# A change to a kernel

A Trainium2 kernel in raw Bass. Each change is traced through the code before it is run; then its result is given, and at the end why.

## The inputs

From the reference program:

~~~python
D_MODEL = 1024
BATCH = 1
SEQ = 256
DEPTH = 1
DEC_BATCH = 1
DEC_SEQ = 1024
PAST_LEN = 256
GRID_W = 64
ROPE_THETA = 10000.0
NORM_EPS = 1e-6
MLA_HEADS = 4
QK_NOPE = 128
QK_ROPE = 64
V_HEAD = 128
Q_LORA = 384
KV_LORA = 256
MLA_WIDTH = MLA_HEADS * V_HEAD
SSM_HEADS = 8
SSM_HEAD_DIM = 64
SSM_WIDTH = SSM_HEADS * SSM_HEAD_DIM
SSM_GROUPS = 2
D_STATE = 128
D_CONV = 3
CHUNK = 128
CONV_DIM = SSM_WIDTH + 2 * SSM_GROUPS * D_STATE
MIX_WIDTH = MLA_WIDTH + SSM_WIDTH
IN_WIDTH = Q_LORA + KV_LORA + QK_ROPE + SSM_WIDTH + CONV_DIM + 2 * SSM_HEADS
D_FF = -(-8 * D_MODEL // (3 * 256)) * 256
Q_BLOCK = 128
kernel_name = "hybrid_mla_ssd_prefix_dit_step"
_drawn_inputs = setup_inputs
def setup_inputs(seed: int = 0) -> dict:
    key = jax.random.key(seed)
    ks = iter(jax.random.split(key, 32))
    nrm = lambda shape, s=1.0: jax.random.normal(next(ks), shape, jnp.float32) * s
    gain = lambda shape: 1.0 + 0.1 * jax.random.normal(next(ks), shape, jnp.float32)
    u = jax.random.uniform(next(ks), (DEPTH, 2, SSM_HEADS), jnp.float32)
    dt0 = jnp.exp(u * (math.log(0.1) - math.log(0.001)) + math.log(0.001))
    dt_bias = dt0 + jnp.log(-jnp.expm1(-dt0))
    a_log = jnp.log(jax.random.uniform(next(ks), (DEPTH, 2, SSM_HEADS), jnp.float32, 1.0, 16.0))
    return {
        "x_prompt": nrm((BATCH, SEQ, D_MODEL)),
        "x_sample": nrm((DEC_BATCH, DEC_SEQ, D_MODEL)),
        "cache_ckv": nrm((DEC_BATCH, DEPTH, PAST_LEN, KV_LORA)),
        "cache_krope": nrm((DEC_BATCH, DEPTH, PAST_LEN, QK_ROPE)),
        "state_ssm": nrm((DEC_BATCH, DEPTH, 2, SSM_HEADS, SSM_HEAD_DIM, D_STATE), 0.1),
        "c": nrm((DEC_BATCH, D_MODEL)),
        "c_ctx": nrm((D_MODEL,)),
        "w_mod": nrm((DEPTH, D_MODEL, 6 * D_MODEL), D_MODEL ** -0.5),
        "b_mod": nrm((DEPTH, 6 * D_MODEL), 0.01),
        "g_pre_mix": gain((DEPTH, D_MODEL)),
        "g_post_mix": gain((DEPTH, D_MODEL)),
        "w_in": nrm((DEPTH, D_MODEL, IN_WIDTH), D_MODEL ** -0.5),
        "g_q": gain((DEPTH, Q_LORA)),
        "w_uq": nrm((DEPTH, Q_LORA, MLA_HEADS * (QK_NOPE + QK_ROPE)), Q_LORA ** -0.5),
        "g_kv": gain((DEPTH, KV_LORA)),
        "w_ukv": nrm((DEPTH, KV_LORA, MLA_HEADS * (QK_NOPE + V_HEAD)), KV_LORA ** -0.5),
        "conv_w": nrm((DEPTH, D_CONV, CONV_DIM), D_CONV ** -0.5),
        "conv_b": nrm((DEPTH, CONV_DIM), 0.01),
        "dt_bias": dt_bias,
        "a_log": a_log,
        "d_skip": gain((DEPTH, SSM_HEADS)),
        "g_ssm_out": gain((DEPTH, SSM_WIDTH)),
        "w_out": nrm((DEPTH, MIX_WIDTH, D_MODEL), MIX_WIDTH ** -0.5),
        "g_pre_ffn": gain((DEPTH, D_MODEL)),
        "g_post_ffn": gain((DEPTH, D_MODEL)),
        "w_gate": nrm((DEPTH, D_MODEL, D_FF), D_MODEL ** -0.5),
        "w_up": nrm((DEPTH, D_MODEL, D_FF), D_MODEL ** -0.5),
        "w_down": nrm((DEPTH, D_FF, D_MODEL), D_FF ** -0.5),
    }
def setup_inputs(seed=0):
    import zlib
    import numpy as np
    out = dict(_drawn_inputs(seed))
    spreads = {}
    factors = {'cache_ckv': 5.022,
     'cache_krope': 8.0,
     'b_mod': 3.304,
     'g_q': 8.0,
     'conv_b': 4.158,
     'd_skip': 22.349,
     'state_ssm': 53.891}
    for name, (base, spread) in spreads.items():
        noise = np.random.default_rng([zlib.crc32(name.encode()), seed]).standard_normal(out[name].shape)
        drawn = base * np.exp(spread * noise) if base else spread * noise
        out[name] = __import__('jax').numpy.asarray(drawn.astype(out[name].dtype))
    for name, factor in factors.items():
        out[name] = (out[name] * factor).astype(out[name].dtype)
    return out
~~~

## The kernel

This version passes the check below. Parts that the changes do not touch are left out, as marked.

~~~python
import itertools
from contextlib import ExitStack
import concourse.bass as bass
from concourse import mybir
P = 128
F32 = mybir.dt.float32
F32R = mybir.dt.float32r
BF16 = mybir.dt.bfloat16
ALU = mybir.AluOpType
ACT = mybir.ActivationFunctionType
AX_X = mybir.AxisListType.X
D = 1024
KD = D // P
N_LAT, N_PROMPT, N_CACHE = 1024, 256, 256
T = N_LAT + N_PROMPT
NT = T // P
NT_LAT = N_LAT // P
BLOCKS = [(0, 512), (512, 512), (1024, 256)]
EPS = 1e-6
HEADS, NOPE, ROPE, VD = 4, 128, 64, 128
Q_LORA, KV_LORA = 384, 256
KQ, KKV = Q_LORA // P, KV_LORA // P
SCALE = float(NOPE + ROPE) ** -0.5
NKEY = T + N_CACHE
# ... lines 25 to 28 left out
HT, TH, TC, FH = NT // 2, T // 2, T // 4, FT // 2
# ... lines 30 to 45 left out
class Chain:
    def __init__(self, eng, sem):
        self.eng, self.sem, self.n = eng, sem, 0
    def mark(self, ins):
        ins.then_inc(self.sem, 1)
        self.n += 1
    def wait(self, back=0):
        self.eng.wait_ge(self.sem, self.n - back)
    def link(self, ins):
        self.mark(ins)
        self.wait()
class Layer:
    def __init__(self, nc, dram, outs):
        self.nc, self.dram, self.outs, self.sems, self.old, self.home = nc, dram, outs, [], [], {}
# ... lines 60 to 66 stand in the diff
        self.sems.append(self.nc.alloc_semaphore(name=name))
        return self.sems[-1]
    def own_sem(self, name):
        return self.nc.alloc_semaphore(name=name)
# ... lines 71 to 74 left out
    def clear_old(self):
        for s in self.old:
            self.nc.sync.sem_clear(s)
def flat(ap):
    return ap.rearrange("p a b -> p (a b)")
# ... lines 80 to 82 left out
class Turn:
    def __init__(self, L, tag, xn, psX, full, hT_hi, hT_lo, scale_col, shift_col):
        self.L, self.xn, self.psX, self.full = L, xn, psX, full
        self.hi, self.lo, self.a, self.s = hT_hi, hT_lo, scale_col, shift_col
        self.slots, self.banks = full.shape[1], psX.shape[1]
        self.transposed, self.modulated, self.rounded, self.h_ready = (
            L.sem(f"{tag}_{n}") for n in ("transposed", "modulated", "rounded", "h_ready"))
# ... lines 90 to 109 left out
    def dve(self, dve, first, last):
        for n in range(first, last):
# ... lines 112 to 114 left out
            dve.tensor_copy(self.hi[:, k, c0:c0 + w], self.full[:, n % self.slots, :w]).then_inc(self.rounded, 1)
            dve.wait_ge(self.rounded, n + 1)
            dve.tensor_tensor(self.lo[:, k, c0:c0 + w], self.full[:, n % self.slots, :w],
                              self.hi[:, k, c0:c0 + w].bitcast(F32), ALU.subtract).then_inc(self.h_ready, 1)
class NormStage:
    def __init__(self, L, st, tag, xn):
# ... lines 121 to 126 left out
        self.x_loaded = [L.sem(f"{tag}_x_loaded{i}") for i in range(4)]
        self.squared, self.meansq, self.rstd_ready, self.xn_ready, self.const = (
            L.sem(f"{tag}_{n}") for n in ("squared", "meansq", "rstd_ready", "xn_ready", "const"))
# ... lines 130 to 140 left out
    def pool_rstd(self, pool, t):
        pool.wait_ge(self.meansq, t + 1)
        pool.tensor_tensor(self.rstd[:, t:t + 1], self.ms[:, t:t + 1], self.neghalf[:],
                           ALU.pow).then_inc(self.rstd_ready, 1)
    def dve_step(self, dve, t):
# ... lines 146 to 149 left out
        if t >= 1:
            u = t - 1
            dve.wait_ge(self.rstd_ready, u + 1)
            dve.tensor_scalar(self.xn[:, u, :], self.xin[:, u % 4, :], self.rstd[:, u:u + 1], None,
                              ALU.mult).then_inc(self.xn_ready, 1)
class ModStage:
    def __init__(self, L, st, tag, first, last, banks, depth, slots):
        self.L, self.first, self.last, self.banks, self.depth, self.slots = L, first, last, banks, depth, slots
        self.ring = L.sb(st, f"{tag}_wring", [P, depth, KD, MOD_W])
        self.hi, self.lo = (L.sb(st, f"{tag}_w_{n}", [P, slots, KD, MOD_W], F32R) for n in ("hi", "lo"))
# ... lines 160 to 163 left out
        self.loaded = [L.sem(f"{tag}_w_loaded{i}") for i in range(depth)]
        self.row_out = [L.own_sem(f"{tag}_row_out{i}") for i in range(2)]
        self.hi_ready, self.lo_ready, self.product, self.row_ready, self.turned, self.col_ready = (
            L.sem(f"{tag}_{n}") for n in ("w_hi", "w_lo", "product", "row_ready", "turned", "col_ready"))
# ... lines 168 to 171 left out
        return sum(self.is_gate(i) for i in range(self.first, j))
# ... lines 173 to 187 left out
    def dve_lo(self, dve, j):
        i = j - self.first
        dve.wait_ge(self.hi_ready, i + 1)
        dve.tensor_tensor(self.lo[:, i % self.slots, :, :], self.ring[:, i % self.depth, :, :],
                          self.hi[:, i % self.slots, :, :].bitcast(F32), ALU.subtract).then_inc(self.lo_ready, 1)
# ... lines 193 to 239 left out
def phase_norm1(L):
    nc = L.nc
    with ExitStack() as st:
# ... lines 243 to 246 left out
        c_hi, c_lo = (L.sb(st, f"cond_{n}", [P, KD * 2], F32R) for n in ("hi", "lo"))
        c_ld, k_ld, silu, dch = (L.sem(n) for n in ("cond_loaded", "const_loaded", "cond_silu", "n1_dve"))
# ... lines 249 to 254 left out
        def _(sp):
            sp.dma_start(cond[:], L.dram["cond"]).then_inc(c_ld, 16)
            for j in range(NT):
# ... lines 258 to 260 left out
                if j == 0:
                    sp.dma_start(L.cols[:], L.dram["cols"]).then_inc(k_ld, 16)
                    sp.dma_start(L.const[:], L.dram["const"]).then_inc(k_ld, 16)
        @block.gpsimd
        def _(pool):
# ... lines 266 to 269 left out
        def _(act):
# ... lines 271 to 277 left out
        def _(dve):
# ... lines 279 to 299 left out
        def _(pe):
# ... lines 301 to 305 left out
                    pe.wait_ge(k_ld, 32)
                if j >= 1:
                    mod.pe_turn(pe, j - 1)
def split3(pe, out, w_hi, w_lo, x_hi, x_lo, first, last, onto=False):
# ... lines 310 to 315 stand in the diff
    with ExitStack() as st:
        raw = L.sb(st, "win_raw", [P, 2, KD, P])
        w_hi = L.sb(st, "win_hi", [P, 2, KD, P], F32R)
        w_lo = L.sb(st, "win_lo", [P, 2, KD, P], F32R)
        conv = L.sb(st, "conv_acc", [P, T])
        cc = L.sb(st, "cache_in", [P, 2, KV_LORA])
        cr = L.sb(st, "cachek_in", [P, 2, 2, ROPE])
        cst = L.sb(st, "cache_turned", [P, 3, N_CACHE])
# ... lines 324 to 330 left out
        def at(name, home, skip, shape, dt=F32):
            return nc.alloc_sbuf_tensor_at(name, shape, dt, offset=L.home[home] + skip)
        wz_hi, wz_lo = (at(f"wz_{n}", home, 0, [P, KD, SW], F32R) for n, home in (("hi", "m2_wring"), ("lo", "m2_w_hi")))
        in_hi, in_lo = (at(f"chunks_{n}", f"hT_{n}", 0, [P, KD, T]) for n in ("hi", "lo"))
        xw = at("xw", "win_raw", 0, [P, 2, SW])
        tmp = at("s_tmp", "win_raw", 4096, [P, SW])
        st_in = at("st_in", "cache_in", 0, [P, 2, 4, DS])
        pick = at("pick", "win_hi", 0, [66, 2, 16, P], F32R)
        maskb = at("maskb", "conv_acc", 0, [P, 2, 4, P], BF16)
        ddiag = at("ddiag", "conv_acc", 2048, [P, 4, P])
        identb = at("identb", "conv_acc", 4096, [P, P], BF16)
# ... lines 342 to 347 stand in the diff
        yv = at("yv", "m2_w_hi", 6144, [P, 2, SW])
        fin = at("fin", "m2_w_hi", 10240, [P, 2, SW])
        cb = at("cb", "m2_w_hi", 14336, [P, 2, P])
        turn = Turn(L, "n1", L.xn, psP[:, 1, :, :], conv[:, 0:1024].rearrange("p (a n) -> p a n", a=2), L.hT_hi,
                    L.hT_lo, L.scale1, L.mod[:, 0:KD, :])
        loaded = [L.sem(f"win_loaded{i}") for i in range(2)]
        (hi_ready, lo_ready, used, act_read, dve_read, conv_ready, conv_read, dch, ach, mod_done, c_loaded, t_loaded,
         ip_consts, squares, summed, kvn_ready, qn_ready, out_copied) = (L.sem("ip_" + n) for n in (
             "win_hi", "win_lo", "used", "act_read", "dve_read", "conv_ready", "conv_read", "dve", "act", "mod_scale",
             "c_loaded", "t_loaded", "consts", "squares", "summed", "kvn_ready", "qn_ready", "out_copied"))
# ... lines 358 to 371 stand in the diff
        eoff, wgt, cdrow = (L.dtf[:, i, :, :] for i in range(3))
        dt_raw, u2 = L.xbcT[:, 3, :], L.xbcT[:, 5, :]
        feat = L.xbcT[:, 4, :].rearrange("p (i c h) -> p i c h", i=8, h=16)
        v, e, w, lw, cq, t3, dt = (feat[:, i, :, :] for i in range(7))
        da, u, up = e, lw, cq
        rnd = nc.alloc_sbuf_tensor_at("dt_rnd", [P, NT, 16], F32R, offset=L.o_xbc + 4 * T * 4 + 7 * NT * 16 * 4)
# ... lines 378 to 386 left out
        (swapped, dt_copied, dt_turned, dt_pe, dt_act, dt_dve, fch, packed, pack_clear, u_turned, u_read) = (
            L.sem("dt_" + n) for n in ("swapped", "copied", "turned", "pe", "act", "dve", "feats", "packed", "clear",
                                       "u_turned", "u_read"))
        u_stored = L.own_sem("u_stored")
# ... lines 391 to 405 left out
        chunk = lambda c: slice(c * P, (c + 1) * P)
# ... lines 407 to 427 left out
        def _(sp):
            def load(ct):
                if ct >= 2:
                    sp.wait_ge(lo_ready, ct - 1)
                sp.dma_start(raw[:, ct % 2, :, :], L.dram["w_in"][ct]).then_inc(loaded[ct % 2], 16)
# ... lines 433 to 435 left out
            sp.dma_start(table[:], L.dram["rope_table_in"]).then_inc(t_loaded, 16)
            sp.dma_start(fold_in[:], L.dram["fold_in"]).then_inc(t_loaded, 16)
            sp.dma_start(cc[:], L.dram["cache_ckv"][0, 0].rearrange("(a p) n -> p a n", p=P)).then_inc(c_loaded, 16)
            for r in range(2):
                sp.dma_start(cr[:, :, r, :], L.dram["cache_krope"][0, 0].rearrange("(a p) n -> p a n", p=P)
# ... lines 441 to 448 left out
            L.clear_old()
            sp.wait_ge(out_stored, 32)
            sp.wait_ge(cache_stored, 32)
# ... lines 452 to 458 stand in the diff
                        sp.dma_start(L.outs["ssm"][0, 0, d].rearrange("(a h) p n -> (h p) a n", a=4),
# ... lines 460 to 467 stand in the diff
            pool.memset(eps[:], EPS).then_inc(ip_consts, 1)
            for m, (kind, i) in enumerate(SEQUENCE):
                if kind == "kv" and i == 1:
# ... lines 471 to 479 left out
                if kind == "cache":
# ... lines 481 to 483 left out
                    pool.dma_start(L.kr_s[:, T:NKEY], cst[:, 2, :]).then_inc(cache_stored, 16)
                if kind == "sumkv":
                    pool.wait_ge(kvn_ready, 2)
                    pool.dma_start(L.kv_s.rearrange("a p t -> p a t")[:, :, 0:T], L.xbcT[:, 6:8, :]
                                   ).then_inc(kv_stored, 16)
# ... lines 489 to 494 left out
                if kind == "sumq":
                    pool.wait_ge(qn_ready, KQ)
                    pool.dma_start(L.q_s.rearrange("a p t -> p a t"), L.xbcT[:, 3:6, :]).then_inc(q_stored, 16)
                if kind == "fold":
                    pool.wait_ge(act_read, reads(m, False))
                    pool.dma_start(L.kr_s[:, 0:T], L.xbcT[:, 2, :]).then_inc(kr_stored, 16)
            for sem, n in ((u_stored, 2), (kv_stored, 1), (q_stored, 1), (kr_stored, 1), (cache_stored, 2), (out_stored, 2)):
                pool.wait_ge(sem, 16 * n)
# ... lines 503 to 507 left out
            def decay(c):
                if c == NT_LAT - 1:
                    return
                pool.wait_ge(sf_ready, c + 1)
                pool.tensor_tensor(heads(decayed[:]), heads(sf[:, c % 2, :]), across(cdrow[:, c, 0:8], SP_), ALU.mult
                                   ).then_inc(dec_ready, 1)
            def rstd(c):
                pool.wait_ge(squared, c + 1)
                p.link(pool.tensor_scalar(ms[:, c:c + 1], ss[:, c:c + 1], 1.0 / SW, EPS, ALU.mult, ALU.add))
                pool.tensor_tensor(rs[:, c:c + 1], ms[:, c:c + 1], nh[:], ALU.pow).then_inc(rstd_ready, 1)
            def load_u(c):
                if c >= 2:
                    pool.wait_ge(seg_done, c - 1)
                pool.dma_start(pick[64:66, c % 2, :, :], L.u_s[:, :, chunk(c)]).then_inc(u_loaded[c % 2], 16)
# ... lines 522 to 524 left out
            def weigh(c):
                pool.wait_ge(s_mm, NS + c)
                pool.tensor_tensor(heads4(quads(xw[:, 0, :])), heads4(xs(c)), per_head(wgt[:, c, 0:8]), ALU.mult
                                   ).then_inc(xwf_ready, 1)
# ... lines 529 to 538 left out
        def _(act):
            chain = Chain(act, ach)
            def split(ct):
# ... lines 542 to 550 left out
                act.activation(w_hi[:, ct % 2, :, :], raw[:, ct % 2, :, :], ACT.Copy).then_inc(hi_ready, 1)
            def square(src, dst):
                act.activation(L.xbcT[:, dst, :], L.xbcT[:, src, :], ACT.Square).then_inc(squares, 1)
# ... lines 554 to 557 left out
            for m, (kind, i) in enumerate(SEQUENCE):
# ... lines 559 to 562 left out
                src = flat(bank(m))[:, 0:T]
                if kind == "rope":
                    until(act, m)
                    act.wait_ge(turn.h_ready, 24)
                    act.activation(conv[64:128, :], src[0:64, :], ACT.Copy).then_inc(swapped, 1)
                    act.activation(dt_raw[64:80, :], src[64:80, :], ACT.Copy).then_inc(dt_copied, 1)
                if kind == "xbc":
                    n = xbc_order.index(i)
                    act.wait_ge(conv_ready, n + 1)
                    if i >= 6:
                        act.wait_ge(kv_stored, 16)
# ... lines 574 to 576 left out
                    elif i == 2:
                        act.wait_ge(qn_ready, KQ)
                    elif i == 3:
                        act.wait_ge(q_stored, 16)
# ... lines 581 to 686 left out
        def _(dve):
# ... lines 688 to 749 left out
            def take_u(n):
                which, c = U_PIECES[n]
                dve.wait_ge(u_turned, n + 1)
                dst = (u2, L.up2)[which]
# ... lines 754 to 758 left out
            for m, (kind, i) in enumerate(SEQUENCE):
# ... lines 760 to 768 left out
                src = flat(bank(m))
# ... lines 770 to 842 left out
            for i, c in enumerate(steps):
# ... lines 844 to 854 left out
                dst = quads(fin[:, 1, :]) if c == NT_LAT else sb_in(c - 1)
# ... lines 856 to 873 left out
            for c in range(NT):
# ... lines 875 to 886 left out
                else:
                    dve.wait_ge(dec_ready, c + 1 - (c >= NT_LAT))
                    dst = fin[:, 0, :] if c == NT - 1 else sf[:, 1 - c % 2, :]
# ... lines 890 to 902 left out
        def _(pe):
# ... lines 904 to 1004 left out
            def z_tile(i):
# ... lines 1006 to 1011 left out
                else:
                    pe.wait_ge(z_copied, i - 1)
# ... lines 1014 to 1016 left out
                mm.then_inc(z_done, 1)
            def turn_x(i):
                c = down[i]
                if i >= 2:
                    pe.wait_ge(x_copied, 2 * i - 2)
                else:
                    pe.wait_ge(sf_ready, 1)
# ... lines 1024 to 1028 left out
                mm.then_inc(x_turned, 1)
            def contribution(n, c, slot, dst):
                if n < NS:
                    pe.wait_ge(xw_ready, n + 1)
                else:
                    pe.wait_ge(xwf_ready, c + 1)
# ... lines 1035 to 1037 left out
                mm.then_inc(s_mm, 1)
# ... lines 1039 to 1062 left out
            def y_turn(c):
                pe.wait_ge(yn_ready, c + 1)
                for a in range(4):
                    mm = pe.transpose(A[0][:, chunk(a)], yn[:, chunk(a)], L.ident)
                mm.then_inc(y_turned, 1)
            pe.wait_ge(consts, 9)
            pe.wait_ge(ones_set, 1)
            pe.wait_ge(s_ready, NS)
            pe.wait_ge(x_copied, 2 * NT)
            pe.wait_ge(z_copied, NT)
            def scores(c):
                if c >= 1:
                    pe.wait_ge(cb_read, c)
                if c >= 3:
                    pe.wait_ge(mix_ready, c - 2)
# ... lines 1078 to 1083 left out
            for c in range(NT):
                pe.wait_ge(sf_ready, c + 1)
# ... lines 1086 to 1107 left out
                if c >= 1:
                    if c + 1 < NT:
                        pe.wait_ge(cb_read, c + 2)
                    if c >= 2:
                        pe.wait_ge(mix_ready, c - 1)
                    y_turn(c - 1)
            pe.wait_ge(sf_ready, NT + 1)
            for d in range(2):
                for a in range(4):
                    mm = pe.transpose(A[1 + d][:, chunk(a)], fin[:, d, chunk(a)], L.ident)
                mm.then_inc(fin_mm, 1)
            pe.wait_ge(mix_ready, NT - 1)
            y_turn(NT - 1)
def phase_attention(L):
# ... lines 1122 to 1160 stand in the diff
        n_groups = lambda u: sum(len(groups(units[i][1])) for i in range(u))
        width = lambda t: len(key_tiles(t)) * P
        def pieces(u):
            t, base = units[u][1], T * (u % 2)
            if t >= NT_LAT:
                return [(base, N_LAT, N_PROMPT)]
            if base == 0:
                return [(0, 0, 512), (512, 512, 512), (1024, T, N_CACHE)]
            return [(1536, 0, 512), (2048, 512, 512), (1280, T, N_CACHE)]
# ... lines 1170 to 1176 left out
        RING = [3, 4, 1, 0, 2]
# ... lines 1178 to 1183 left out
        n_proj = lambda h: sum(len(projections(i)) for i in range(h))
        n_high = lambda h: n_proj(h) - 3 * h
        def of_kind(h, kind):
            return [(b, n_proj(h) + i, i) for i, (k, b) in enumerate(projections(h)) if k == kind]
        def high_index(h, i):
            return n_high(h) + i - 3
        def operand(kind, b):
            c0, w = stage[kind][b]
            if kind == "v":
                return v_hi[:, c0:c0 + 2, :, :], v_lo[:, c0:c0 + 2, :, :], 512
            if kind == "fold":
                return qr[:, c0:c0 + w], qr[64:128, c0:c0 + w], w
            hi, lo = (kn_hi, kn_lo) if kind == "k" else (q_hi, q_lo)
# ... lines 1197 to 1225 stand in the diff
                    hi, _, w = operand(kind, b)
                    src = psS[:, RING[i % 5], :w]
                    act.wait_ge(proj, n + 1)
                    if kind == "v":
                        src = src.rearrange("p (a h v) -> p a h v", a=2, h=2)
                    act.activation(hi, src, ACT.Copy).then_inc(hi_done, 1)
            def exp(u):
                w, base = width(units[u][1]), T * (u % 2)
                act.wait_ge(nm_ready, u + 1)
                act.activation(prob[:, u % 3, 0:w], S[:, base:base + w], ACT.Exp, bias=nm[:, u:u + 1], scale=SCALE,
                               accum_out=sm[:, u:u + 1]).then_inc(e_ready, 1)
            def pt(u):
# ... lines 1238 to 1240 left out
                for i, g in enumerate(groups(units[u][1])):
                    act.wait_ge(pt_done, g0 + i + 1)
                    act.activation(pt_hi[:, g[0]:g[-1] + 1, r:r + P], psPT[:, (g0 + i) % 2, 0:len(g), :], ACT.Copy
                                   ).then_inc(pth_ready, 1)
            def out(pair):
                act.wait_ge(pv, pair + 1)
                if pair >= 1:
# ... lines 1248 to 1255 stand in the diff
            act.wait_ge(in_lo, len(landed))
            for h in range(HEADS):
                for t in range(NT):
                    u = h * NT + t
# ... lines 1260 to 1264 left out
                    if t == 5 and h + 1 < HEADS:
# ... lines 1266 to 1278 left out
        def _(dve):
            c = Chain(dve, dch)
            def split(h):
# ... lines 1282 to 1288 left out
                dve.sem_inc(w_split, 1)
            def rotate(h):
                for b, n, i in of_kind(h, "qrope"):
                    c0, w = BLOCKS[b]
                    dve.wait_ge(proj, n + 1)
                    dve.tensor_tensor(prod[:, c0:c0 + w], psS[:, RING[i % 5], :w], L.table[:, c0:c0 + w], ALU.mult
                                      ).then_inc(drained, 1)
            def low(h, kind):
                for b, n, i in of_kind(h, kind):
                    hi, lo, w = operand(kind, b)
                    src = psS[:, RING[i % 5], :w]
                    dve.wait_ge(hi_done, high_index(h, i) + 1)
                    if kind == "v":
                        src = src.rearrange("p (a h v) -> p a h v", a=2, h=2)
                    if kind == "fold":
                        src, hi = src[64:128, :], lo
                    dve.tensor_tensor(lo, src, hi.bitcast(F32), ALU.subtract).then_inc(drained, 1)
            def maximum(u):
                w, base = width(units[u][1]), T * (u % 2)
                dve.wait_ge(score, u + 1)
                dve.tensor_reduce(mx[:, u:u + 1], S[:, base:base + w], AX_X, ALU.max).then_inc(m_ready, 1)
                dve.wait_ge(m_ready, u + 1)
                dve.tensor_scalar(nm[:, u:u + 1], mx[:, u:u + 1], -SCALE, None, ALU.mult).then_inc(nm_ready, 1)
            def invert(u):
                dve.wait_ge(e_ready, u + 1)
                dve.reciprocal(rc[:, u:u + 1], sm[:, u:u + 1]).then_inc(rc_ready, 1)
            def out(pair):
                h, t = units[2 * pair]
                dve.wait_ge(rb_ready, pair + 1)
                dve.tensor_tensor(L.mixA[:, h, t * P:(t + 2) * P], psO[:, 0:2 * P], rb[:], ALU.mult
                                  ).then_inc(o_read, 1)
            def pt(u, part):
                g0, r = n_groups(u), (u % 2) * P
                for i, g in enumerate(groups(units[u][1])):
                    if (i >= 2) == bool(part):
                        dve.wait_ge(pth_ready, g0 + i + 1)
                        dve.tensor_tensor(pt_lo[:, g[0]:g[-1] + 1, r:r + P], psPT[:, (g0 + i) % 2, 0:len(g), :],
                                          pt_hi[:, g[0]:g[-1] + 1, r:r + P].bitcast(F32), ALU.subtract
# ... lines 1327 to 1342 stand in the diff
                    if t >= 2:
                        pt(u - 2, 0)
                    if t % 2 == 0 and t >= 4:
                        out(u // 2 - 2)
# ... lines 1347 to 1351 left out
                    if t == 5 and h + 1 < HEADS:
                        split(h + 1)
                if h + 1 < HEADS:
# ... lines 1355 to 1366 left out
                if h + 1 < HEADS:
# ... lines 1368 to 1370 left out
        def _(pe):
            def project(h, kind):
                for b, n, i in of_kind(h, kind):
                    if i == 0:
                        pe.wait_ge(w_split, h + 1)
                    if i >= 5:
                        pe.wait_ge(drained, n - 4)
# ... lines 1378 to 1384 stand in the diff
                        pe.wait_ge(drained, n_proj(h) + b + 1)
                        mm = pe.matmul(bank[:, :w], L.fold, prod[:, c0:c0 + w], start=True, stop=True)
                    elif kind == "v":
                        for j in range(2):
                            ks = slice((c0 + j) * P, (c0 + j + 1) * P)
                            for k in range(KKV):
                                mm = split3(pe, bank[:, j * 256:(j + 1) * 256], L.ckv_hi[:, k, ks], L.ckv_lo[:, k, ks],
                                            wv_hi[:, k, :], wv_lo[:, k, :], k == 0, k == KKV - 1)
                    else:
                        w_hi, w_lo, x_hi, x_lo, kn = ((wk_hi, wk_lo, L.ckv_hi, L.ckv_lo, KKV) if kind == "k" else
                                                      (wq_hi, wq_lo, L.qn_hi, L.qn_lo, KQ))
                        cols = slice(128, 256) if kind == "qrope" else slice(0, 128)
# ... lines 1397 to 1399 left out
                    mm.then_inc(proj, 1)
            def scores(u, part):
# ... lines 1402 to 1405 left out
                if u == 0:
                    pe.wait_ge(in_lo, len(landed))
                if u % NT == 0 and part == 0:
                    pe.wait_ge(drained, n_proj(units[u][0] + 1))
                elif u % NT >= 1 + (part == 0):
                    pe.wait_ge(e_ready, u - 1 + part)
# ... lines 1412 to 1433 left out
            def values(pair, part):
# ... lines 1435 to 1449 left out
                pe.wait_ge(rc_ready, 2 * pair + 2)
# ... lines 1451 to 1487 left out
def phase_mix_ffn(L):
# ... lines 1489 to 1495 left out
    def at(name, offset, shape, dt=F32):
        return nc.alloc_sbuf_tensor_at(name, shape, dt, offset=o_v + offset)
# ... lines 1498 to 1540 left out
    rows = at("fi_rows", 0, [P, 2, D])
# ... lines 1542 to 1548 left out
    with ExitStack() as st:
# ... lines 1550 to 1586 left out
        chunk = lambda c: slice(c * TC, (c + 1) * TC)
        v_view = lambda i, part: v_part(i, part).rearrange("p k (t c) -> p k t c", c=P)
        def block_of(r, n):
            raw = raws[n % 2]
# ... lines 1591 to 1626 left out
        def _(sp):
# ... lines 1628 to 1717 left out
            def store_out(t):
                sp.wait_ge(y_r, t + 1)
                dst = (L.outs["sample"][0, t * P:(t + 1) * P, :] if t < NT_LAT else
# ... lines 1721 to 1736 left out
        def _(pool):
# ... lines 1738 to 1748 left out
        def _(act):
# ... lines 1750 to 1880 left out
            def keep(s):
                for u in range(HT):
# ... lines 1883 to 1885 left out
                    dst = {0: acc_a, 2: acc_b, 3: acc_c}[s]
# ... lines 1887 to 1922 left out
        def _(dve):
# ... lines 1924 to 1959 left out
            def w_low(q):
                n, r = divmod(q, NP)
                raw = raws[n % 2]
# ... lines 1963 to 2186 left out
        def _(pe):
# ... lines 2188 to 2210 left out
            for n in range(FT):
                for r in range(NP):
# ... lines 2213 to 2224 left out
                    for c in range(2):
# ... lines 2226 to 2239 left out
                        dst = (psA, psC, psA, psD, psA, psA, psD)[r](c)
# ... lines 2241 to 2279 left out
def hybrid_layer_kernel(nc, dram, outs):
    with ExitStack() as stack:
        L = Layer(nc, dram, outs)
        sb = L.sb
        L.const = sb(stack, "const", [P, N_CONST])
        L.ident = L.const[:, K_ID:K_ID + P]
        L.fold = L.const[:, K_FOLD:K_FOLD + P]
        L.cols = sb(stack, "cols", [P, N_COLS])
        L.mod = sb(stack, "mod", [P, 6 * KD, 2])
        L.scale1, L.scale2 = (sb(stack, f"scale{i}", [P, KD, 2]) for i in (1, 2))
        L.y1 = nc.dram_tensor("y1_scratch", (NT, P, D), F32, kind="Internal").ap()
        L.mixS = nc.dram_tensor("ssm_mix_scratch", (NT, P, SW), F32, kind="Internal").ap()
        L.u_s = nc.dram_tensor("u_scratch", (2, 16, T), F32, kind="Internal").ap()
        L.q_s = nc.dram_tensor("q_scratch", (KQ, P, T), F32, kind="Internal").ap()
        L.kv_s = nc.dram_tensor("kv_scratch", (KKV, P, NKEY), F32, kind="Internal").ap()
        L.kr_s = nc.dram_tensor("kr_scratch", (P, NKEY), F32, kind="Internal").ap()
        L.hv = nc.dram_tensor("hid_variants", (7, FH, P, TH), F32, kind="Internal").ap()
        L.gate_rows = nc.dram_tensor("gate_rows", (2, 6 * D), F32, kind="Internal").ap()
        with ExitStack() as ssm:
            L.xbcT = sb(ssm, "xbcT", [P, N_XBC, T], side="right")
            L.o_xbc = nc.sbuf_top
            L.dtT = sb(ssm, "dtT", [P, T], side="right")
            L.up2 = nc.alloc_sbuf_tensor_at("up2", [66, T], F32R, offset=nc.sbuf_top)
# ... lines 2303 to 2310 stand in the diff
        with ExitStack() as mixer:
# ... lines 2312 to 2321 stand in the diff
_OUTS = [("prompt", (1, N_PROMPT, D)), ("sample", (1, N_LAT, D)), ("ckv", (1, 1, N_PROMPT, KV_LORA)),
         ("krope", (1, 1, N_PROMPT, ROPE)), ("ssm", (1, 1, 2, SH, SP_, DS))]
def shape_constants(np):
    const = np.zeros((P, N_CONST), np.float32)
# ... lines 2326 to 2341 left out
    table = np.zeros((P, T), np.float32)
# ... lines 2343 to 2345 left out
        for part, sign in ((0, -1.0), (1, 1.0)):
# ... lines 2347 to 2350 left out
def kernel(**inputs):
# ... lines 2352 to 2355 left out
    const, table = shape_constants(np)
# ... lines 2357 to 2376 left out
    w_uq = a["w_uq"][0].reshape(Q_LORA, HEADS, NOPE + ROPE).transpose(1, 0, 2)
    w_uq = np.concatenate([w_uq, w_uq[:, :, NOPE + swap]], axis=2)
# ... lines 2379 to 2393 left out
        "w_uq": np.stack([k_tiles(w) for w in w_uq]), "w_uk": np.stack([k_tiles(w_ukv[:, h, :NOPE]) for h in range(HEADS)]),
        "w_uv": np.stack([k_tiles(w_ukv[:, h:h + 2, NOPE:].reshape(KV_LORA, 2 * VD)) for h in range(0, HEADS, 2)]), "w_out": a["w_out"][0],
# ... lines 2396 to 2399 left out
    arrays, dram = {}, {}
    for name, v in dram_arrays.items():
        arrays[f"in_{name}"] = np.ascontiguousarray(v)
        dram[name] = nc.dram_tensor(f"in_{name}", v.shape, F32, kind="ExternalInput").ap()
    outs = {n: nc.dram_tensor(f"out_{n}", shape, F32, kind="ExternalOutput").ap() for n, shape in _OUTS}
# ... lines 2405 to 2407 left out
~~~

## The check

Each version is built for the chip and then run in the instruction-level simulator with its race detector on. The run must end, and the outputs must be finite and agree with the reference within bounds. A version can fail by a data race, a semaphore race, a deadlock, NaN or inf, wrong values, a read of memory that it has not written, or a refusal by the build. The simulator fills memory that was never written with NaN and refuses most reads of bytes that still belong to an earlier tile. The race detector takes semaphore waits and drains, with what follows from them, as order. Queue order serves between TensorE's matmuls and transposes, except in the row-tile case below; on another engine it does not order a compute instruction's write after an earlier compute instruction's read, whatever the distance. It also counts as data races, when nothing orders them, two engines on one PSUM bank and 32-partition quadrant, reads included; two matmuls from different row tiles of one tiling mode into one bank and quadrant; and two Pool instructions in which different Q7 cores both read or both write the same 16 partitions, the cores being counted from each operand's start partition. A wait on an engine's compute instruction covers its earlier compute instructions. Most reads of SBUF or PSUM bytes last written under another tensor's name are refused, padding included.

## Change 1, to the kernel above

~~~diff
--- before.py
+++ after.py
@@ -60,7 +60,10 @@
     def sb(self, stack, name, shape, dt=F32, side="left"):
         if side == "left":
             self.home[name] = self.nc.sbuf_base
-        return stack.enter_context(self.nc.sbuf_tensor(name, shape, dt, side=side))
+        tensor = stack.enter_context(self.nc.sbuf_tensor(name, shape, dt, side=side))
+        if side == "right":
+            self.home[name] = self.nc.sbuf_top
+        return tensor
     def ps(self, stack, name, shape):
         return stack.enter_context(self.nc.psum_tensor(name, shape, F32))
     def sem(self, name):
@@ -310,6 +313,11 @@
     pe.matmul(out, w_hi, x_hi, start=first, stop=False, skip_group_check=onto)
     pe.matmul(out, w_hi, x_lo, start=False, stop=False, skip_group_check=onto)
     return pe.matmul(out, w_lo, x_hi, start=False, stop=last, skip_group_check=onto)
+def load_landed(L, sp, rows, c):
+    chunk, b = slice(c * P, (c + 1) * P), c // 4
+    sp.dma_start(rows[:, 4:7, chunk], L.q_s.rearrange("a p t -> p a t")[:, :, chunk]).then_inc(L.q_in[b], 16)
+    sp.dma_start(rows[:, 0:2, chunk], L.kv_s.rearrange("a p t -> p a t")[:, :, chunk]).then_inc(L.kv_in[b], 16)
+    sp.dma_start(rows[:, 2, chunk], L.kr_s[:, chunk]).then_inc(L.kr_in, 16)
 def phase_front(L):
     nc = L.nc
     L.next_phase()
@@ -342,6 +350,13 @@
         nh = at("y_nh", "conv_acc", 4352, [P, 1])
         ss, ms, rs = (at(f"y_{n}", "conv_acc", 4384 + 64 * k, [P, NT]) for k, n in enumerate(("ss", "ms", "rs")))
         sf = at("sf", "cond_st", 0, [P, 2, SW])
+        L.rows = in_hi
+        L.table = at("rope_table", "hT_lo", 6 * T * 4, [P, T])
+        L.wq_raw = at("wq_raw", "hT_lo", 7 * T * 4, [P, KQ, 256])
+        L.wk_raw = at("wk_raw", "hT_lo", 7 * T * 4 + KQ * 1024, [P, KKV, P])
+        L.wv_raw = at("wv_raw", "cache_in", 4096, [P, KKV, 256])
+        L.early = [L.home["hT_hi"], L.home["hT_hi"] + 4 * T * 4, L.home["hT_lo"] + 6 * T * 4, L.home["hT_lo"] + 7 * T * 4,
+                   L.home["hT_lo"] + 7 * T * 4 + KQ * 1024, L.home["cache_in"] + 4096]
         seg = at("seg", "m2_wring", 0, [P, 16, P])
         wt = at("wt", "m2_wring", 8192, [P, 2, SH, P])
         off_b, yn, decayed = (at(n, "m2_w_hi", 2048 * k, [P, SW]) for k, n in enumerate(("off_b", "yn", "decayed")))
@@ -358,14 +373,18 @@
         kv_stored, kr_stored, q_stored, cache_stored, out_stored = (L.own_sem("ip_" + n) for n in (
             "kv_stored", "kr_stored", "q_stored", "cache_stored", "out_stored"))
         u_loaded = [L.own_sem(f"ss_u{i}") for i in range(2)]
-        (ones_set, xwf_ready, mix_stored, st_loaded, st_turned, sch, z_done, z_copied, x_turned, x_copied, xw_ready, s_mm,
+        mix_stored, fin_out = (L.own_sem("ss_" + n) for n in ("mix_stored", "fin_out"))
+        L.w_early, L.cache_in, L.kr_in = (L.own_sem("at_" + n) for n in ("w_early", "cache_in", "kr_in"))
+        L.q_in, L.kv_in = ([L.own_sem(f"at_{n}_in{b}") for b in range(3)] for n in ("q", "kv"))
+        L.mix_stored, L.fin_out = mix_stored, fin_out
+        (ones_set, xwf_ready, st_loaded, st_turned, sch, z_done, z_copied, x_turned, x_copied, xw_ready, s_mm,
          s_ready, cb_done, cb_read, seg_done, exp_done, off_done, off_read, w_ready, diag_done, y_ready, squared,
-         rstd_ready, yn_ready, y_turned, mix_ready, sf_ready, dec_ready, fin_mm, fin_cp, fin_out, consts, pch) = (
+         rstd_ready, yn_ready, y_turned, mix_ready, sf_ready, dec_ready, fin_mm, fin_cp, consts, pch) = (
              L.sem("ss_" + n) for n in (
-                 "ones", "xwf_ready", "mix_stored", "st_loaded", "st_turned", "sch", "z_done", "z_copied", "x_turned",
+                 "ones", "xwf_ready", "st_loaded", "st_turned", "sch", "z_done", "z_copied", "x_turned",
                  "x_copied", "xw_ready", "s_mm", "s_ready", "cb_done", "cb_read", "seg_done", "exp_done", "off_done",
                  "off_read", "w_ready", "diag_done", "y_ready", "squared", "rstd", "yn_ready", "y_turned", "mix_ready",
-                 "sf_ready", "dec_ready", "fin_mm", "fin_cp", "fin_out", "consts", "pch"))
+                 "sf_ready", "dec_ready", "fin_mm", "fin_cp", "consts", "pch"))
         block = st.enter_context(nc.Block())
         last_mod = MOD_ALL - MOD_EARLY
         table = L.dtT
@@ -452,7 +471,21 @@
             for d in range(2):
                 sp.dma_start(st_in[:, d, :, :], L.dram["state_ssm"][0, 0, d].rearrange("(a h) p n -> (h p) a n", a=4)
                              ).then_inc(st_loaded, 16)
+            sp.wait_ge(z_done, NT)
+            for dst, name in ((L.table, "rope_table"), (L.wq_raw, "w_uq"), (L.wk_raw, "w_uk"), (L.wv_raw, "w_uv")):
+                src = L.dram[name] if name == "rope_table" else L.dram[name][0]
+                sp.dma_start(dst[:], src).then_inc(L.w_early, 16)
+            sp.wait_ge(kv_stored, 16)
+            sp.wait_ge(kr_stored, 16)
+            sp.wait_ge(q_stored, 16)
             for c in range(NT):
+                if c >= 1:
+                    sp.wait_ge(mix_stored, 16 * c)
+                    load_landed(L, sp, in_hi, c - 1)
+                if c - 1 == 5:
+                    sp.dma_start(in_hi[:, 3, 0:2 * N_CACHE].rearrange("p (k t) -> p k t", k=2),
+                                 L.kv_s.rearrange("a p t -> p a t")[:, :, T:NKEY]).then_inc(L.cache_in, 16)
+                    sp.dma_start(in_hi[:, 3, 2 * N_CACHE:3 * N_CACHE], L.kr_s[:, T:NKEY]).then_inc(L.cache_in, 16)
                 if c == NT - 1:
                     sp.wait_ge(fin_cp, 2)
                     for d in range(2):
@@ -460,8 +493,6 @@
                                      st_in[:, d, :, :]).then_inc(fin_out, 16)
                 sp.wait_ge(mix_ready, c + 1)
                 sp.dma_start(quads(L.mixS[c]), zt(c)).then_inc(mix_stored, 16)
-            sp.wait_ge(fin_out, 32)
-            sp.wait_ge(mix_stored, 16 * NT)
         @block.gpsimd
         def _(pool):
             pool.memset(L.ones[:], 1.0).then_inc(ip_consts, 1)
@@ -1122,39 +1153,34 @@
     nc = L.nc
     L.next_phase()
     with ExitStack() as st:
-        wq_raw = L.sb(st, "wq_raw", [P, KQ, 256])
-        wk_raw = L.sb(st, "wk_raw", [P, KKV, P])
-        wv_raw = L.sb(st, "wv_raw", [P, KKV, 256])
+        wq_raw, wk_raw, wv_raw, wk_hi, wk_lo = L.wq_raw, L.wk_raw, L.wv_raw, L.wk_hi, L.wk_lo
         wq_hi, wq_lo = (L.sb(st, f"wq_{n}", [P, KQ, 256], F32R) for n in ("hi", "lo"))
-        wk_hi, wk_lo = (L.sb(st, f"wk_{n}", [P, KKV, P], F32R) for n in ("hi", "lo"))
         wv_hi, wv_lo = (L.sb(st, f"wv_{n}", [P, KKV, 256], F32R) for n in ("hi", "lo"))
         kn_hi, kn_lo = (L.sb(st, f"kn_{n}", [P, NKEY], F32R) for n in ("hi", "lo"))
         v_hi, v_lo = (L.sb(st, f"v_{n}", [P, NKEY // P, 2, VD], F32R) for n in ("hi", "lo"))
         q_hi, q_lo = (L.sb(st, f"q_{n}", [P, T], F32R) for n in ("hi", "lo"))
-        qr = L.sb(st, "q_rope", [P, T], F32R)
+        qr, prob = L.qr, L.prob
         prod = L.sb(st, "q_prod", [P, T])
-        prob = L.sb(st, "prob", [P, 3, T])
         pt_hi, pt_lo = (L.sb(st, f"pt_{n}", [P, NT, 2 * P], F32R) for n in ("hi", "lo"))
-        mx, nm, sm, rc = (L.sb(st, f"sm_{n}", [P, HEADS * NT]) for n in ("mx", "nm", "sum", "rec"))
+        (mx, nm, sm, rc), rb = L.sums, L.rb
         psS = L.ps(st, "psScore", [P, 5, 512])
         psPT = L.ps(st, "psPT", [P, 2, 4, P])
         psO = L.ps(st, "psO", [P, 4 * P])
-        rb = L.sb(st, "reciprocals", [P, 2 * P])
         (wl, wvl, w_hi_r, w_split, proj, drained, hi_done, score, m_ready, nm_ready, e_ready,
          pt_done, pth_ready, ptl_ready, pv, o_read, dch) = (L.sem("at_" + n) for n in (
              "wl", "wvl", "w_hi", "w_split", "proj", "drained", "hi_done", "score", "m_ready",
              "nm_ready", "e_ready", "pt_done", "pth_ready", "ptl_ready", "pv", "o_read", "dch"))
         S = flat(psS[:])
-        q_in, kv_in = prob, flat(L.mixA[:])[:, 0:KKV * NKEY].rearrange("p (k t) -> p k t", k=KKV)
-        kr_in = flat(L.mixA[:])[:, KKV * NKEY:(KKV + 1) * NKEY]
-        keys3 = [(0, 512), (512, 512), (1024, 512)]
-        landed = ([(q_in[:, :, c:c + w], L.qn_hi[:, :, c:c + w], L.qn_lo[:, :, c:c + w],
-                    L.q_s.rearrange("a p t -> p a t")[:, :, c:c + w]) for c, w in BLOCKS] +
-                  [(kv_in[:, :, c:c + w], L.ckv_hi[:, :, c:c + w], L.ckv_lo[:, :, c:c + w],
-                    L.kv_s.rearrange("a p t -> p a t")[:, :, c:c + w]) for c, w in keys3] +
-                  [(kr_in, L.kr_hi[:], L.kr_lo[:], L.kr_s)])
-        in_loaded = [L.sem(f"at_in_loaded{i}") for i in range(len(landed))]
-        rc_ready, rb_ready, in_hi, in_lo, t_loaded = (L.sem("at_" + n) for n in ("rc", "rb", "in_hi", "in_lo", "table"))
+        rows = L.rows
+        cache = rows[:, 3, 0:2 * N_CACHE].rearrange("p (k t) -> p k t", k=2)
+        part = lambda raw, hi, lo, c, w, sem, n: (raw, hi[:, :, c:c + w], lo[:, :, c:c + w], sem, n)
+        landed = ([part(rows[:, 4:7, c:c + w], L.qn_hi, L.qn_lo, c, w, L.q_in[b], w // 8) for b, (c, w) in enumerate(BLOCKS)] +
+                  [part(rows[:, 0:2, c:c + w], L.ckv_hi, L.ckv_lo, c, w, L.kv_in[b], w // 8)
+                   for b, (c, w) in enumerate(BLOCKS)] +
+                  [part(cache, L.ckv_hi, L.ckv_lo, T, N_CACHE, L.cache_in, 32),
+                   (rows[:, 2, :], L.kr_hi[:, 0:T], L.kr_lo[:, 0:T], L.kr_in, 16 * NT),
+                   (rows[:, 3, 2 * N_CACHE:3 * N_CACHE], L.kr_hi[:, T:NKEY], L.kr_lo[:, T:NKEY], L.cache_in, 32)])
+        rc_ready, rb_ready, in_hi, in_lo = (L.sem("at_" + n) for n in ("rc", "rb", "in_hi", "in_lo"))
         units = [(h, t) for h in range(HEADS) for t in range(NT)]
         key_tiles = lambda t: list(range(NT_LAT, NT)) if t >= NT_LAT else list(range(NT_LAT)) + [NT, NT + 1]
         groups = lambda t: [list(range(g, min(g + 4, len(key_tiles(t))))) for g in range(0, len(key_tiles(t)), 4)]
@@ -1197,29 +1223,29 @@
             return hi[:, c0:c0 + w], lo[:, c0:c0 + w], w
         @block.sync
         def _(sp):
-            for h in range(HEADS):
-                if h >= 1:
-                    sp.wait_ge(w_split, h)
+            sp.wait_ge(L.mix_stored, 16 * NT)
+            load_landed(L, sp, rows, NT - 1)
+            L.clear_old()
+            for h in range(1, HEADS):
+                sp.wait_ge(w_split, h)
                 sp.dma_start(wq_raw[:], L.dram["w_uq"][h]).then_inc(wl, 16)
                 sp.dma_start(wk_raw[:], L.dram["w_uk"][h]).then_inc(wl, 16)
                 if h % 2 == 0:
                     sp.dma_start(wv_raw[:], L.dram["w_uv"][h // 2]).then_inc(wvl, 16)
-                if h == 0:
-                    for i, (dst, _, _, src) in enumerate(landed):
-                        sp.dma_start(dst, src).then_inc(in_loaded[i], 16)
-                        if i == 0:
-                            sp.dma_start(L.table[:], L.dram["rope_table"]).then_inc(t_loaded, 16)
-            L.clear_old()
+            sp.wait_ge(L.fin_out, 32)
         @block.scalar
         def _(act):
             def split(h):
-                act.wait_ge(wl, 32 * (h + 1))
-                if h >= 1:
+                if h == 0:
+                    act.wait_ge(L.w_early, 64)
+                else:
+                    act.wait_ge(wl, 32 * h)
                     act.wait_ge(proj, n_proj(h))
                 act.activation(wq_hi[:], wq_raw[:], ACT.Copy).then_inc(w_hi_r, 1)
                 act.activation(wk_hi[:], wk_raw[:], ACT.Copy).then_inc(w_hi_r, 1)
                 if h % 2 == 0:
-                    act.wait_ge(wvl, 16 * (h // 2 + 1))
+                    if h >= 2:
+                        act.wait_ge(wvl, 16 * (h // 2))
                     act.activation(wv_hi[:], wv_raw[:], ACT.Copy).then_inc(w_hi_r, 1)
             def high(h, kind):
                 for b, n, i in of_kind(h, kind):
@@ -1248,8 +1274,8 @@
                     act.wait_ge(o_read, pair)
                 act.activation(rb[:], psO[:, 2 * P:4 * P], ACT.Copy).then_inc(rb_ready, 1)
             split(0)
-            for i, (src, hi, _, _) in enumerate(landed):
-                act.wait_ge(in_loaded[i], 16)
+            for src, hi, _, sem, n in landed:
+                act.wait_ge(sem, n)
                 act.activation(hi, src, ACT.Copy).then_inc(in_hi, 1)
             for kind in order[1:]:
                 high(0, kind)
@@ -1327,16 +1353,16 @@
                                           ).then_inc(ptl_ready, 1)
             def split_in(first, last):
                 for i in range(first, last):
-                    src, hi, lo, _ = landed[i]
+                    src, hi, lo = landed[i][:3]
                     dve.wait_ge(in_hi, i + 1)
                     dve.tensor_tensor(lo, src, hi.bitcast(F32), ALU.subtract).then_inc(in_lo, 1)
             split(0)
             split_in(0, 3)
-            dve.wait_ge(t_loaded, 16)
             rotate(0)
-            split_in(3, 7)
+            split_in(3, len(landed))
             for kind in order[1:]:
                 low(0, kind)
+            dve.wait_ge(L.fin_out, 32)
             for h in range(HEADS):
                 for t in range(NT):
                     u = h * NT + t
@@ -1378,7 +1404,7 @@
                     elif h >= 1:
                         pe.wait_ge(e_ready, h * NT - (0 if i == 4 else 1 if i == 3 else 2))
                     if h == 0 and kind in ("qrope", "k"):
-                        pe.wait_ge(in_lo, b + 1 if kind == "qrope" else b + 4)
+                        pe.wait_ge(in_lo, b + 1 if kind == "qrope" else (4, 5, 7)[b])
                     c0, w = stage[kind][b]
                     bank = psS[:, RING[i % 5], :]
                     if kind == "fold":
@@ -2303,8 +2329,8 @@
             L.dtf = sb(ssm, "dt_feats", [P, 3, NT, 16], side="right")
             L.ones = sb(ssm, "ones", [P, P], side="right")
             L.xn = L.xbcT[:].rearrange("p a t -> p (a t)").rearrange("p (t d) -> p t d", d=D)
+            L.cond_st = sb(ssm, "cond_st", [P, KD, P], F32R, side="right")
             with ExitStack() as proj:
-                L.cond_st = sb(proj, "cond_st", [P, KD, P], F32R)
                 phase_norm1(L)
                 L.hT_hi, L.hT_lo = (sb(proj, f"hT_{n}", [P, KD, T], F32R) for n in ("hi", "lo"))
                 phase_front(L)
@@ -2312,10 +2338,22 @@
             L.mixA = sb(mixer, "mixA", [P, HEADS, T])
             L.o_v = nc.sbuf_base - HEADS * T * 4
             with ExitStack() as attn:
-                L.table = sb(attn, "rope_table", [P, T])
+                L.prob = sb(attn, "prob", [P, 3, T])
                 L.qn_hi, L.qn_lo = (sb(attn, f"qn_{n}", [P, KQ, T], F32R) for n in ("hi", "lo"))
+                L.qr = sb(attn, "q_rope", [P, T], F32R)
+                sb(attn, "rope_table_home", [P, T])
+                sb(attn, "wq_raw_home", [P, KQ, 256])
+                sb(attn, "wk_raw_home", [P, KKV, P])
                 L.ckv_hi, L.ckv_lo = (sb(attn, f"ckv_{n}", [P, KKV, NKEY], F32R) for n in ("hi", "lo"))
-                L.kr_hi, L.kr_lo = (sb(attn, f"kr_{n}", [P, NKEY], F32R) for n in ("hi", "lo"))
+                L.kr_hi = sb(attn, "kr_hi", [P, NKEY], F32R)
+                L.sums = [sb(attn, f"sm_{n}", [P, HEADS * NT]) for n in ("mx", "nm", "sum", "rec")]
+                L.rb = sb(attn, "reciprocals", [P, 2 * P])
+                sb(attn, "st_in_home", [P, 608])
+                sb(attn, "wv_raw_home", [P, KKV, 256])
+                L.wk_hi, L.wk_lo = (sb(attn, f"wk_{n}", [P, KKV, P], F32R) for n in ("hi", "lo"))
+                assert [L.home[n] for n in ("mixA", "prob", "rope_table_home", "wq_raw_home", "wk_raw_home", "wv_raw_home")
+                        ] == L.early
+                L.kr_lo = sb(attn, "kr_lo", [P, NKEY], F32R)
                 phase_attention(L)
             L.hraw = sb(mixer, "hraw", [P, 2, 2, HT, 4, P], side="right")
             phase_mix_ffn(L)
~~~

### Trace

**Step 1, hunks in order.**
- `sb`: records `home` for right-side tensors from `nc.sbuf_top`, after allocation.
- `load_landed`: three DMAs per chunk from `q_s`, `kv_s`, `kr_s` into `rows` slots 4:7, 0:2 and 2, on `q_in[b]`, `kv_in[b]`, `kr_in`.
- Front names: `L.rows = in_hi`; `rope_table`, `wq_raw`, `wk_raw`, `wv_raw` placed at fixed offsets; `L.early` lists the addresses.
- Front semaphores: `mix_stored` and `fin_out` become `own_sem`; nine new ones.
- Front sync queue: waits `z_done`, early weight loads, store waits, per-chunk landing; the two closing waits go.
- Attention: raw weights, `prob`, `qr`, sums, `rb`, `wk_hi/lo` come from `L`; `landed` has nine entries; sync, scalar, vector and tensor waits are renumbered.
- Top level: `cond_st` moves to the right side; the `attn` stack is reordered and gets an address assert.

**Step 2, does the assert hold?** T*4 = 5120 bytes. `cond_st` has left the left side, so `hT_hi` and `mixA` both start right after the same outer tensors. `mixA` takes 4*5120, so `prob` is at hT_hi+20480, as listed. Relative to `hT_lo` (hT_hi+40960): `prob` ends at -5120, `qn_hi` at 10240, `qn_lo` at 25600, `qr` at 30720 = 6*5120, which is the table's place. The table ends at 35840, `wq_raw` (3072) at 38912, `wk_raw` (1024) at 39936. `ckv_hi` and `ckv_lo` (12288 each) end at 64512, `kr_hi` (6144) at 70656, sums 4*160 at 71296, `rb` at 72320, `st_in_home` 2432 at 74752.
The front side: `hT_lo` ends at 40960, then raw, hi, lo 3*8192 and conv 5120 give `cache_in` = 70656, and +4096 = 74752. The figures are equal, provided the allocator adds no padding to 160-byte tensors (a multiple of 32).

**Step 3, does `sf` still sit on `cond_st`?** `self.home[name] = self.nc.sbuf_top` after entry matches the use in `L.o_xbc = nc.sbuf_top`, so it is the start. `sf` is 2*512*4 = 4096 bytes and `cond_st` is 8*128*4 = 4096. It fits exactly.

**Step 4, space.** The attention total from `mixA`: 40960+76800 = 117760; `wv_raw` ends there less nothing: hT_lo+76800. Then `wk_hi/lo` 2048 and `kr_lo` 6144 reach 125952. `wq` 6144, `wv` 4096, `kn` 12288, `v` 24576, `q` 10240, `prod` 5120, `pt` 20480 add 82944, giving 208896. The SBUF page of the Trainium skill gives about 208 KiB usable, so about 4,000 remain for `const`, `cols`, `mod` (384) and the scales (128). `N_CONST` and `N_COLS` are left out. Identity and fold take 1024 and two masks would take another 1024. The growth is 2432 bytes. This cannot be totalled, and stays a risk.

**Step 5, early weight loads.** `sp.wait_ge(z_done, NT)` with NT = 10 covers the tensor engine's earlier reads of `hT_lo`. Does anything else use `hT_lo` slots 6 and 7? The slices of `in_lo` for `sb_in` and the turned B are left out. The sizes are x 4 slots, z 4, backward state 4, turned B 2: 14 of 16, so two can be free. No printed line contradicts it. `wv_raw` lies on `cst` bytes 1024 to 3072; its readers are the cache stores, covered by `sp.wait_ge(cache_stored, 32)`. `st_in` ends at +4096, where `wv_raw` begins.

**Step 6, chunk landing.** c = 1: `sp.wait_ge(mix_stored, 16)`, then chunk 0 is loaded. The store of `zt(0)` was the only one in flight, so 16 is exact. c = 6: waits 96, loads chunk 5, then slot 3 columns 0:768, which is chunks 0 to 5, all retired. c = 9: loads chunk 8. Chunk 9 follows in attention after `sp.wait_ge(L.mix_stored, 16 * NT)`.
Could x of chunk c-1 still be read? The tensor engine issues `y_turn(c - 1)` in trip c, after trip c-1's contribution, which waited on `xwf_ready`. `mix_ready` for c-1 depends on that turn, and the store on `mix_ready`. Those reads are ordered before the load. The exact slices `xs` and `zt` are left out.
The DRAM sources are guarded by `kv_stored`, `kr_stored`, `q_stored` at 16 and the cache by 32. No producer of those waits on the later sync work, so no cycle shows.

**Step 7, work in flight across the phase.** Remaining: the store of `zt(9)`, the four early loads on `w_early`, the landing loads, and two DMAs out of `st_in`. `qn_hi` starts on slot 7 of `in_hi`, a possible home of `zt`. Its last block waits `q_in[2]` = 256//8 = 32, which needs chunk 9's load, issued only after `mix_stored` 160. Blocks 0 and 1 wait 64 and concern chunks already stored. `st_in` lies under the sums, `rb` and the home pad. The vector engine waits `L.fin_out` 32 before the first `mx`; scalar's `sm` follows `nm_ready`, and `rb` comes later through the `rc_ready` wait in `values`. Both are ordered.

**Step 8, semaphore counts.** `kr_in` is 10*16 = 160 = `16 * NT`. `cache_in` 32, `w_early` 4*16 = 64. All are waited at their totals, so partial counts of DMAs sharing one semaphore cannot mislead. `wl` for h=1 waits 32, h=3 waits 96; `wvl` for h=2 waits 16. These match loads starting at h=1. `L.clear_old()` clears only `L.sem` names; the new ones are `own_sem`. Those allocations rise by eleven while ten `L.sem` ones go; the full count is not printed.

**Step 9, attention reads.** `in_lo` order: q 1 to 3, kv 4 to 6, cache 7, kr 8 and 9. The third key block (1024, 512) needs kv2 and cache, hence 7 in `(4, 5, 7)`. Scores wait `len(landed)` = 9. `t_loaded` was removed; `rotate(0)` waits `proj`, the tensor engine waited `w_split`, and that follows scalar's `w_early` 64, so the table has landed.
`prob` overwrites slots 4:7 only after `act.wait_ge(in_lo, len(landed))`. `mixA` overwrites slots 0:4 after `rb_ready`, downstream of the same count. `rows`, `table` and the raw weights are read through the very handles the DMAs wrote, so no name changes.

**Step 10, weighing.** No fault is found in the printed lines. The riskiest new access is the write of `in_hi` chunks while the scan still runs, closed by `sp.wait_ge(mix_stored, 16 * c)`. Next comes `qn_hi` over the last `zt`, closed by the `q_in[2]` count. What could still break is a refusal for space or alignment, or an unseen user of `hT_lo` slots 6 and 7. The forecast is that the version passes.

Verdict before the run: it passes the check (chance of passing: 77 in 100).

### Result

The version passed the check. It also gave the right result on a Trainium2 chip.

## Why change 1 passed

A near version read memory that it had not written, or went out of bounds:

~~~text
RuntimeError: Attempt to read data for sbuf tensor wq_raw (id: 84) accessed memory that's potentially conflicting with
  - wq_next_472 (line 340, 
~~~

From that version to this one:

~~~diff
--- before.py
+++ after.py
@@ -351,9 +351,10 @@
         ss, ms, rs = (at(f"y_{n}", "conv_acc", 4384 + 64 * k, [P, NT]) for k, n in enumerate(("ss", "ms", "rs")))
         sf = at("sf", "cond_st", 0, [P, 2, SW])
-        table_at = at("rope_table_next", "hT_lo", 6 * T * 4, [P, T])
-        wq_at = at("wq_next", "hT_lo", 7 * T * 4, [P, KQ, 256])
-        wk_at = at("wk_next", "hT_lo", 7 * T * 4 + KQ * 1024, [P, KKV, P])
-        wv_at = at("wv_next", "cache_in", 4096, [P, KKV, 256])
-        L.early = [L.home["hT_hi"] + 4 * T * 4, L.home["hT_lo"] + 6 * T * 4, L.home["hT_lo"] + 7 * T * 4,
+        L.rows = in_hi
+        L.table = at("rope_table", "hT_lo", 6 * T * 4, [P, T])
+        L.wq_raw = at("wq_raw", "hT_lo", 7 * T * 4, [P, KQ, 256])
+        L.wk_raw = at("wk_raw", "hT_lo", 7 * T * 4 + KQ * 1024, [P, KKV, P])
+        L.wv_raw = at("wv_raw", "cache_in", 4096, [P, KKV, 256])
+        L.early = [L.home["hT_hi"], L.home["hT_hi"] + 4 * T * 4, L.home["hT_lo"] + 6 * T * 4, L.home["hT_lo"] + 7 * T * 4,
                    L.home["hT_lo"] + 7 * T * 4 + KQ * 1024, L.home["cache_in"] + 4096]
         seg = at("seg", "m2_wring", 0, [P, 16, P])
@@ -472,5 +473,5 @@
                              ).then_inc(st_loaded, 16)
             sp.wait_ge(z_done, NT)
-            for dst, name in ((table_at, "rope_table"), (wq_at, "w_uq"), (wk_at, "w_uk"), (wv_at, "w_uv")):
+            for dst, name in ((L.table, "rope_table"), (L.wq_raw, "w_uq"), (L.wk_raw, "w_uk"), (L.wv_raw, "w_uv")):
                 src = L.dram[name] if name == "rope_table" else L.dram[name][0]
                 sp.dma_start(dst[:], src).then_inc(L.w_early, 16)
@@ -1162,10 +1163,8 @@
         prod = L.sb(st, "q_prod", [P, T])
         pt_hi, pt_lo = (L.sb(st, f"pt_{n}", [P, NT, 2 * P], F32R) for n in ("hi", "lo"))
-        mx, nm, sm, rc = (L.sb(st, f"sm_{n}", [P, HEADS * NT]) for n in ("mx", "nm", "sum", "rec"))
-        late_rows = nc.alloc_sbuf_tensor_at("landing_rows", [P, 7, T], F32, offset=L.home["mixA"])
+        (mx, nm, sm, rc), rb = L.sums, L.rb
         psS = L.ps(st, "psScore", [P, 5, 512])
         psPT = L.ps(st, "psPT", [P, 2, 4, P])
         psO = L.ps(st, "psO", [P, 4 * P])
-        rb = L.sb(st, "reciprocals", [P, 2 * P])
         (wl, wvl, w_hi_r, w_split, proj, drained, hi_done, score, m_ready, nm_ready, e_ready,
          pt_done, pth_ready, ptl_ready, pv, o_read, dch) = (L.sem("at_" + n) for n in (
@@ -1173,8 +1172,8 @@
              "nm_ready", "e_ready", "pt_done", "pth_ready", "ptl_ready", "pv", "o_read", "dch"))
         S = flat(psS[:])
-        rows = L.mixA
+        rows = L.rows
         cache = rows[:, 3, 0:2 * N_CACHE].rearrange("p (k t) -> p k t", k=2)
         part = lambda raw, hi, lo, c, w, sem, n: (raw, hi[:, :, c:c + w], lo[:, :, c:c + w], sem, n)
-        landed = ([part(prob[:, :, c:c + w], L.qn_hi, L.qn_lo, c, w, L.q_in[b], w // 8) for b, (c, w) in enumerate(BLOCKS)] +
+        landed = ([part(rows[:, 4:7, c:c + w], L.qn_hi, L.qn_lo, c, w, L.q_in[b], w // 8) for b, (c, w) in enumerate(BLOCKS)] +
                   [part(rows[:, 0:2, c:c + w], L.ckv_hi, L.ckv_lo, c, w, L.kv_in[b], w // 8)
                    for b, (c, w) in enumerate(BLOCKS)] +
@@ -1226,5 +1225,5 @@
         def _(sp):
             sp.wait_ge(L.mix_stored, 16 * NT)
-            load_landed(L, sp, late_rows, NT - 1)
+            load_landed(L, sp, rows, NT - 1)
             L.clear_old()
             for h in range(1, HEADS):
@@ -1364,4 +1363,5 @@
             for kind in order[1:]:
                 low(0, kind)
+            dve.wait_ge(L.fin_out, 32)
             for h in range(HEADS):
                 for t in range(NT):
@@ -2342,13 +2342,16 @@
                 L.qn_hi, L.qn_lo = (sb(attn, f"qn_{n}", [P, KQ, T], F32R) for n in ("hi", "lo"))
                 L.qr = sb(attn, "q_rope", [P, T], F32R)
-                L.table = sb(attn, "rope_table", [P, T])
-                L.wq_raw = sb(attn, "wq_raw", [P, KQ, 256])
-                L.wk_raw = sb(attn, "wk_raw", [P, KKV, P])
+                sb(attn, "rope_table_home", [P, T])
+                sb(attn, "wq_raw_home", [P, KQ, 256])
+                sb(attn, "wk_raw_home", [P, KKV, P])
                 L.ckv_hi, L.ckv_lo = (sb(attn, f"ckv_{n}", [P, KKV, NKEY], F32R) for n in ("hi", "lo"))
                 L.kr_hi = sb(attn, "kr_hi", [P, NKEY], F32R)
+                L.sums = [sb(attn, f"sm_{n}", [P, HEADS * NT]) for n in ("mx", "nm", "sum", "rec")]
+                L.rb = sb(attn, "reciprocals", [P, 2 * P])
+                sb(attn, "st_in_home", [P, 608])
+                sb(attn, "wv_raw_home", [P, KKV, 256])
                 L.wk_hi, L.wk_lo = (sb(attn, f"wk_{n}", [P, KKV, P], F32R) for n in ("hi", "lo"))
-                sb(attn, "fill", [P, 512])
-                L.wv_raw = sb(attn, "wv_raw", [P, KKV, 256])
-                assert [L.home[n] for n in ("prob", "rope_table", "wq_raw", "wk_raw", "wv_raw")] == L.early
+                assert [L.home[n] for n in ("mixA", "prob", "rope_table_home", "wq_raw_home", "wk_raw_home", "wv_raw_home")
+                        ] == L.early
                 L.kr_lo = sb(attn, "kr_lo", [P, NKEY], F32R)
                 phase_attention(L)
~~~

The easiest place to break is the hand-over between phases. Attention reads bytes that the front phase loads early, and the check's rule, printed with it, refuses most reads of SBUF or PSUM bytes last written under another tensor's name.

The near version shows this. It loaded `wq_at`, named "wq_next", and attention read a second tensor at the same address, `sb(attn, "wq_raw", ...)`. The message names that pair: `wq_raw` against `wq_next`. Its table, `wk`, `wv` and landing rows were split between names in the same way; whether they would be refused too was not run.

This version allocates each such tensor once, in the front. `L.wq_raw = at("wq_raw", ...)` is written by the load and read by `act.activation(wq_hi[:], wq_raw[:], ACT.Copy)` through one handle. `L.rows = in_hi` does the same for the landed rows. The `..._home` tensors only reserve the space and are never accessed, while the assert ties the addresses of all of them but `st_in_home` to `L.early`. Recounted from `hT_lo`: table 30720, `wq_raw` 35840, `wk_raw` 38912, `wv_raw` 74752.

The sums, `rb` and a pad now lie over `st_in` (70656 to 74752), which two output DMAs may still be reading. `dve.wait_ge(L.fin_out, 32)` stands before the first `mx` write, and the scalar writes follow from it.

The trace in hindsight. The forecast was right. Step 9 decided it, though in one sentence: `rows`, the table and the raw weights are "read through the very handles the DMAs wrote". Step 2's addresses recount correctly, and so does step 7's cover of `st_in` by the `fin_out` wait. Step 10 ranked the chunk loads during the scan above the naming risk that the near run actually met. Step 5 guessed that `hT_lo` slots 6 and 7 are free, step 6 rested on left-out slices `xs` and `zt`, and step 4 could not total the space. The pass settles that the build found room, that the address assert held, and that the simulator found no race in those overlaps.

To carry over. When a load is moved into an earlier phase at a fixed address, check that the later phase reads it through the same tensor, not through a second name at that address. Check also that whatever now shares the neighbouring bytes waits for output DMAs still reading them.
